# A change to a kernel

A Trainium2 kernel in raw Bass. Each change is traced through the code before it is run; then its result is given, and at the end why.

## The inputs

From the reference program:

~~~python
D_MODEL = 1024
BATCH = 1
SEQ = 512
DEPTH = 1
DEC_BATCH = 8
DEC_SEQ = 4
PAST_LEN = 1024
PAGE_SIZE = 128
D_CONV = D_MODEL // 2
CONV_GROUPS = 8
CONV_W = 3
N_HEADS = 4
HEAD_DK = 64
HEAD_DV = 2 * HEAD_DK
D_ATTN = N_HEADS * HEAD_DV
D_MIX = D_CONV + D_ATTN
D_IN = 3 * D_CONV + 3 * D_ATTN
N_MEM = 256
MEM_HEADS = 4
MEM_DH = D_MODEL // MEM_HEADS
D_FF = 2816
FFN_W = 3
REL_BUCKETS = 32
REL_MAX_EXACT = 16
REL_MAX_DIST = 128
Q_BLOCK = 128
EPS = 1e-6
NEG = -1e30
kernel_name = "hymba_conv_diffattn_decoder_step"
~~~

The reference program's inputs, by name, type and shape:

~~~text
x_prompt: float32 [1, 512, 1024]
x_sample: float32 [8, 4, 1024]
mem_prompt: float32 [1, 256, 1024]
cache_k: float32 [1, 80, 128, 4, 128]
cache_v: float32 [1, 80, 128, 4, 128]
page_table: int32 [8, 8]
state_conv_mix: float32 [1, 8, 2, 512]
state_conv_ffn: float32 [1, 8, 2, 5632]
cache_mem_k: float32 [1, 8, 256, 4, 256]
cache_mem_v: float32 [1, 8, 256, 4, 256]
rel_bias: float32 [32, 4]
norm_mix_w: float32 [1, 1024]
w_in: float32 [1, 1024, 3072]
conv_mix_w: float32 [1, 3, 512]
conv_mix_b: float32 [1, 512]
lambda_q1: float32 [1, 64]
lambda_k1: float32 [1, 64]
lambda_q2: float32 [1, 64]
lambda_k2: float32 [1, 64]
subln_w: float32 [1, 128]
w_out: float32 [1, 1024, 1024]
norm_cross_w: float32 [1, 1024]
norm_mem_w: float32 [1, 1024]
w_cq: float32 [1, 1024, 1024]
w_ckv: float32 [1, 1024, 2048]
w_co: float32 [1, 1024, 1024]
norm_ffn_w: float32 [1, 1024]
w_up: float32 [1, 1024, 5632]
conv_ffn_w: float32 [1, 3, 5632]
conv_ffn_b: float32 [1, 5632]
w_down: float32 [1, 2816, 1024]
norm_final_w: float32 [1024]
~~~

## The kernel

This version passes the check below. Parts that the changes do not touch are left out, as marked.

~~~python
from contextlib import ExitStack
import numpy as np
import concourse.bass as bass
from concourse import mybir
F32 = mybir.dt.float32
F32R = mybir.dt.float32r
I32 = mybir.dt.int32
ALU = mybir.AluOpType
ACT = mybir.ActivationFunctionType
AX = mybir.AxisListType
P = 128
D_MODEL, SEQ, DEC_BATCH, DEC_SEQ, PAST, PAGE = 1024, 512, 8, 4, 1024, 128
D_CONV, HEADS, DK, DV, N_MEM, D_FF, BUCKETS = 512, 4, 64, 128, 256, 2816, 32
MEM_DH = D_MODEL // HEADS
EPS, NEG = 1e-6, -1e30
LAM_INIT = 0.2
KT = D_MODEL // P
CT = D_CONV // P
FT = D_FF // P
HALF_P, HALF_S = SEQ // 2, DEC_BATCH * DEC_SEQ // 2
HALF = HALF_P + HALF_S
TOK = 2 * HALF
BLOCK = [0, P, HALF + HALF_S, HALF + HALF_S + P]
NPAGES = PAST // PAGE
GROUPS, GB = 2, 4
SELF_UNITS = SEQ // P * HEADS
FFN_GROUPS = [range(0, 4), range(4, 8), range(8, 12), range(12, 16), range(16, 22)]
PAIRED = list(range(5, 20, 2))
DIST = 384
W_RING, W_HI_RING = 4, 3
C_PAGE_RING = 8
VEC_ROWS = 5 * KT + 3 * CT + CT + 1
V_MIX, V_CROSS, V_MEM, V_FFN, V_FINAL = 0, KT, 2 * KT, 3 * KT, 4 * KT
V_CW, V_CB, V_SUB = 5 * KT, 5 * KT + 3 * CT, 5 * KT + 4 * CT
def bucket_onehot():
    import math
    m = np.zeros((BUCKETS + 1, DIST), np.float32)
    for col in range(DIST):
        n = col - (P - 1)
        if n < 0:
            m[BUCKETS, col] = 1.0
            continue
        big = 16 + int(np.float32(np.log(np.float32(max(n, 1) / 16.0))) / np.float32(math.log(8.0)) * 16) if n >= 16 else n
        m[min(big, BUCKETS - 1), col] = 1.0
    return m
def row_columns():
    m = np.zeros((P, 5), np.float32)
    for r in range(P):
        if r % 32 < 16:
            m[r, (r % 32) // DEC_SEQ] = 1.0
        else:
            m[r, 4] = 1.0
    return m
OUT_AND_KEYS = [("out", n) for n in range(5)]
OUT_AND_KEYS += [("mem", 0), ("out", 5), ("mem", 1), ("out", 6), ("mem", 2), ("out", 7)]
OUT_AND_KEYS += [("mem", n) for n in range(3, KT)]
LAST_DOWN = f"down{len(FFN_GROUPS) - 1}"
def beside_of(i):
    g = next(g for g, group in enumerate(FFN_GROUPS) if i in group)
    j = i - FFN_GROUPS[g][0]
    return [(f"down{g - 1}", "add", n) for n in (2 * j, 2 * j + 1)] if g and j < 4 else []
def make_ffn_order():
    order = []
    for group in FFN_GROUPS:
        for i in group:
            beside = beside_of(i)
            if i in PAIRED:
                q = PAIRED.index(i)
                order += [("prod", q, r) for r in (1, 2)] + beside[:1] + [("prod", q, r) for r in (5, 6)]
                order += beside[1:] + [("prod", q, r) for r in (7, 3, 4)]
            else:
                order += [("up", "gate", i), ("up", "up", i)] + beside
    return order + [(LAST_DOWN, "add", n) for n in range(KT)]
FFN_ORDER = make_ffn_order()
def make_tiles():
    tiles = []
    def add(phase, kind, i, weight, row0, rows, col):
        tiles.append(dict(phase=phase, kind=kind, i=i, weight=weight, row0=row0, kt=rows // P,
                          col=col, first=all(w["phase"] != phase for w in tiles), n=len(tiles)))
# ... lines 80 to 86 left out
        for j, kind in ((1, "gc"), (2, "u"), (0, "gb")):
# ... lines 88 to 96 left out
    for phase, kind, i in FFN_ORDER:
# ... lines 98 to 105 left out
TILES = make_tiles()
TILE = {(t["phase"], t["kind"], t["i"]): t["n"] for t in TILES}
FIRST_BY_HALF, AFTER_IN = TILE["in", "gb", 0], TILE["out", "add", 0]
BY_HALF = range(FIRST_BY_HALF, AFTER_IN)
VALUES = range(TILE["mem", "value", 0], TILE["mem", "value", KT - 1] + 1)
FFN_FIRST = TILE[FFN_ORDER[0]]
PRODUCTS = [(q, r) for phase, q, r in FFN_ORDER if phase == "prod"]
BY_ACT, BY_DVE = (1, 5, 6, 4), (2, 7, 3)
def make_schedule():
    s = []
    def tile(phase, kind, i):
        s.append(("tile", TILE[phase, kind, i]))
    first, second, third = (TILE["in", "q", h] for h in range(3))
    s += [("apply", "in", 0)] + [("first_split", n, 0, 2) for n in (first, second, third)]
# ... lines 120 to 132 left out
    s += [("near",), ("q_blocks",), ("new_bias",)]
    def keys(g, kq):
        return [("k_score", g, kq, h) for h in range(HEADS)]
    beside = [keys(0, kq) for kq in range(4)]
# ... lines 137 to 148 left out
    for t, step in ((1, ("conv", 0, 2)), (2, ("mix", 0)), (3, ("mix_lo", 0)), (4, ("s_scale", 1)), (5, ("s_turn", 1)), (6, ("conv", 1, 2)),
                    (8, ("mix", 1)), (8, ("p_lo", 0)), (9, ("mix_lo", 1)),
                    (12, ("conv", 2, 2)), (14, ("mix", 2)), (15, ("mix_lo", 2))):
        behind_scores[t].insert(0, step)
    for t, step in ((10, ("s_out", 0)), (11, ("s_out", 1)), (12, ("p_out", 1)), (15, ("p_out", 2))):
# ... lines 154 to 161 left out
        for step in steps:
# ... lines 163 to 173 left out
    def split_due():
        while parts_due:
            s.append(("split_hi", parts_due.pop()))
# ... lines 177 to 223 left out
        tile("cq", "cq", n)
# ... lines 225 to 271 left out
    def split_next(n):
        return [("w_hi", n + 2)] if n + 2 < len(TILES) else [], [("w_lo", n + 2)] if n + 2 < len(TILES) else []
    s.append(("pair_load", 0))
    at = 0
    for j, (phase, kind, n) in enumerate(FFN_ORDER):
# ... lines 277 to 294 left out
        hi, lo = split_next(f)
# ... lines 296 to 337 left out
        hi, lo = split_next(f)
# ... lines 339 to 344 left out
SCHEDULE = make_schedule()
HALVED = {step[1] for step in SCHEDULE if step[0] == "half_tile"}
PARTS = {n: sum(step[:2] == ("part", n) for step in SCHEDULE) for n in range(len(TILES))}
FILLS = {
# ... lines 349 to 355 left out
LAST_CUT = (0, HALF, TOK)
Y_PARTS = [(0, 4), (4, 7), (7, KT)]
def number_fills():
    count = dict(S0=0, S1=0, Y0=0, SB=0, T0=0, T1=0)
    out, held = [], {}
    def use(slot):
        count[slot] += 1
        return slot, count[slot] - 1
    for step in SCHEDULE:
        kind = step[0]
# ... lines 366 to 383 left out
        if kind in ("s_new", "s_norm", "s_rows"):
            uses = [held["s", step[1]]]
        if kind in ("s_out", "p_out"):
            held["out"] = use("T0" if step == ("p_out", 0) else "SB")
        if kind in ("s_out", "s_lo", "p_out", "p_lo"):
# ... lines 389 to 393 left out
        if kind in ("p_norm", "p_scale"):
# ... lines 395 to 414 left out
NUMBERED = number_fills()
PAGE_GROUPS = [(step[1], "k" if step[0] == "k_score" else "v", step[2]) for step in SCHEDULE
               if (step[0] == "k_score" and step[3] == 0) or step[0] == "s_pv"]
PAGE_AREA = [0, 1, 2, 0, 1, 2, 0, 1] + [0, 1] * 4
PAGE_TURN = [PAGE_AREA[:j].count(area) for j, area in enumerate(PAGE_AREA)]
PAGE_LATER = [next((k for k in range(j + 1, len(PAGE_AREA)) if PAGE_AREA[k] == area), None)
              for j, area in enumerate(PAGE_AREA)]
def page_place(n):
    return PAGE_AREA[n // (2 * GB)], n % (2 * GB), PAGE_TURN[n // (2 * GB)]
def self_page(g, cache, kq, b, pg):
    first = PAGE_GROUPS.index((g, cache, kq)) * 2 * GB
    return first + (pg * GB + b if cache == "v" else 2 * b + pg)
def cross_page(g, cache, kt, b):
    return ((g * 2 + (cache == "v")) * 2 + kt) * GB + b
def build(nc, t):
    ctx = ExitStack()
    with ctx:
        sems = {}
        def sem(name):
            if name not in sems:
                sems[name] = ctx.enter_context(nc.semaphore(name))
            return sems[name]
        def sb(name, shape, dtype=F32, stack=ctx, side=None):
            return stack.enter_context(nc.sbuf_tensor(name, shape, dtype, side=side))
# ... lines 439 to 444 left out
        a_hi = sb("a_hi", [P, KT, TOK], F32R)
        a_lo = sb("a_lo", [P, KT, TOK], F32R)
# ... lines 447 to 452 left out
        sub_w = sb("sub_w", [P, 1])
        rstd = sb("rstd", [P, TOK])[:, :]
        rstd_tok = sb("rstd_tok", [P, 5])
        norms_rows = ExitStack()
        norm_area = sb("norm_area", [P, 7 * TOK], F32, norms_rows)
        norms_rows.close()
        pair_raw = ExitStack()
        t_hi = sb("t_hi", [P, 3, 4, P], F32R, pair_raw)
        pair_low = ExitStack()
        t_lo = sb("t_lo", [P, 3, 4, P], F32R, pair_low)
        pair_low.close()
        t_raw = sb("t_raw", [P, 3, 4, P], F32, pair_raw)
        pair_raw.close()
        sb("norm_rows", [P, 5 * TOK])
        split_sums = sb("split_sums", [P, 2, TOK], F32R)
        def lend(area, start, shape):
            n = int(np.prod(shape))
            v = area[:, start:start + n]
            if len(shape) == 1:
                return v
            names = " ".join(f"d{i}" for i in range(len(shape)))
            return v.rearrange(f"p ({names}) -> p {names}", **{f"d{i}": m for i, m in enumerate(shape)})
# ... lines 475 to 489 left out
        c_keys_hi = sb("c_keys_hi", [P, HEADS * 2, SEQ], F32R, right, "right")
        c_keys_lo = sb("c_keys_lo", [P, HEADS * 2, SEQ], F32R, right, "right")
# ... lines 492 to 529 left out
        near_s_raw = o_sb[:, 0:P + DEC_SEQ]
        dist_vec = s_keys[:, 0:12, :].rearrange("p a b -> p (a b)")
        two = ExitStack()
        queries = ExitStack()
        qc_t = sb("qc_t", [P, KT, TOK], F32, queries)
        queries.close()
        mv_parts = sb("mv_parts", [P, 2, 4 * TOK], F32R, two)
        mv_split = [[lend(mv_parts[:, part, :], 1024 * j, (2, 512)) for j in range(2)] for part in range(2)]
        mk_t = sb("mk_t", [P, KT, N_MEM], F32, two)
        mv_tok = sb("mv_tok", [P, 2, D_MODEL], F32, two)
        qc_rows = sb("qc_rows", [P, KT, DEC_BATCH, 32], F32, two)
        c_pages = sb("c_pages", [P, C_PAGE_RING, D_MODEL], F32, two)
        c_small = sb("c_small", [P, 32], F32, two)
        two.close()
        xw = t_raw[:, :, :, :].rearrange("p a b c -> p (a b c)")[:, 0:2 * TOK].rearrange("p (a b) -> p a b", a=2)
        CONV = SEQ + 6 * DEC_BATCH
# ... lines 546 to 565 left out
        proj = [ctx.enter_context(nc.psum_tensor(f"proj{i}", [P, 2, 512], F32)) for i in range(2)]
        score = ctx.enter_context(nc.psum_tensor("score", [P, 2, 512], F32))
        bank = {"S0": score[:, 0, :], "S1": score[:, 1, :], "Y0": proj[1][:, 0, :], "SB": proj[1][:, 1, :]}
        THIRD = TILE["in", "q", 2]
        def tile_banks(n):
            return score if n == THIRD else proj[n % 2]
        unit_bank = [proj[0][:, 0, 0:HALF], proj[0][:, 1, 0:HALF], proj[1][:, 0, 0:HALF]]
        for name in ("T0", "T1"):
            bank[name] = ctx.enter_context(nc.psum_tensor(name, [P, 512], F32))[:, :]
# ... lines 575 to 577 left out
        tile_done = sem("tile_done")
        tile_out = [sem("tile_out0"), sem("tile_out1")]
# ... lines 580 to 583 left out
        def page(n):
            area, at, _ = page_place(n)
            if area > 0:
                return (pages, more_pages)[area - 1][:, at * HEADS * DV:(at + 1) * HEADS * DV]
            rows = early_pages[at // GB][:, CT:KT, :].rearrange("p a b -> p (a b)")
            return rows[:, at % GB * HEADS * DV:(at % GB + 1) * HEADS * DV]
        def wait_page(eng, n):
            area, at, turn = page_place(n)
            eng.wait_ge(sem(f"slot_landed{area}_{at}"), 16 * (turn + 1))
        def wait_cross_page(eng, n):
            eng.wait_ge(sem(f"slot_landed0_{n % C_PAGE_RING}"), 16 * (PAGE_AREA.count(0) + n // C_PAGE_RING + 1))
        def wait_full(eng, use):
            eng.wait_ge(full[use[0]], use[1] + 1)
        def wait_empty(eng, use):
            if use[1] > 0:
                eng.wait_ge(free[use[0]], use[1])
        def wait_taken(eng, slot, n):
            eng.wait_ge(free[slot], n + 1)
        def wait_tile_out(eng, n):
            if n in VALUES:
                eng.wait_ge(sem("mv_out"), 2 * ((n - VALUES.start) // 4 + 1))
            elif n in BY_HALF:
                eng.wait_ge(part_out, 2 * (n - FIRST_BY_HALF) + 2)
            else:
                gone = sum(len(tiles) for tiles in (BY_HALF, VALUES) if n >= tiles.stop)
                eng.wait_ge(tile_out[n % 2], (n - gone) // 2 + 1)
        def wait_product(eng, q, r):
            eng.wait_ge(part_done, len(BY_HALF) + PRODUCTS.index((q, r)) + 1)
        def wait_pair_out(eng, q, r):
            if r in BY_ACT:
                eng.wait_ge(sem("pair_copied"), len(BY_ACT) * q + BY_ACT.index(r) + 1)
            else:
                eng.wait_ge(part_out, 2 * len(BY_HALF) + len(BY_DVE) * q + BY_DVE.index(r) + 1)
        def wait_pair_lo(eng, q, part):
            eng.wait_ge(sem("pair_lo"), 3 * q + (0, 2, 1).index(part) + 1)
        def wait_up_in(eng, i, j):
            eng.wait_ge(sem("up_in"), 2 * i + 1 + j)
            if i in PAIRED:
                eng.wait_ge(sem("pair_scaled"), 2 * PAIRED.index(i) + j + 1)
            else:
                wait_tile_out(eng, TILE["up", ("gate", "up")[j], i])
        def wait_acts_free(eng, i):
            if i < KT:
                eng.wait_ge(tile_done, TILE["co", "add", KT - 1] + 1)
            else:
                g = next(g for g, group in enumerate(FFN_GROUPS) if i - KT in group)
                eng.wait_ge(tile_done, TILE[f"down{g}", "add", KT - 1] + 1)
        def pair_bank(q, r):
            return "T0" if r == 2 else "T1" if r in (3, 5) else ("S0", "S1")[q % 2]
        def free_dims(ap, start, dims):
            return bass.AP(ap.tensor, ap.offset + start, [list(ap.ap[0])] + [list(d) for d in dims])
        def prompt(ap):
            return free_dims(ap, 0, [(HALF + HALF_S, 2), (1, HALF_P)])
        def samples(ap):
            return ap[:, HALF_P:HALF + HALF_S].rearrange("p (a b q) -> p a b q", a=2, q=DEC_SEQ)
        def prompt_of(banks):
            return free_dims(banks, 0, [(512 + HALF_S, 2), (1, HALF_P)])
        def samples_of(banks):
            return free_dims(banks, HALF_P, [(512 - HALF_P, 2), (DEC_SEQ, GB), (1, DEC_SEQ)])
        def sums_of(u, heads=None):
            area = small[:, 56:64] if u // HEADS % 2 == 0 else small[:, 64:72]
            h = u % HEADS
            return area[:, h:h + 5:4] if heads is None else area[:, 0:heads]
        def halves(ap):
            return ap.rearrange("p (a b) -> p a b", a=2)
        def by_half(ap):
            return ap.rearrange("p (a b) -> p a b", a=2)
        def seqs(ap, lo, hi):
            return ap[:, :, lo:hi].rearrange("p (a b) q -> p a b q", a=2)
        def block_cols(ap, k, i):
            if i < 4:
                return ap[:, k, BLOCK[i]:BLOCK[i] + P]
            return ap[:, k, HALF_P:HALF + HALF_S]
        def head_rows(name, j_step, j0, n):
            return free_dims(bank[name], j0, [(j_step, n), (32, GB), (1, DEC_SEQ)])
        split = {"in": (a_hi, a_lo), "out": (b_hi, b_lo), "mem": (a_hi, a_lo), "cq": (c_hi, c_lo),
                 "co": (a_hi, a_lo), "up": (d_hi, d_lo)}
        for g in range(len(FFN_GROUPS)):
            split[f"down{g}"] = (a_hi, a_lo)
        IN_LAST, OUT_LAST = TILE["in", "gb", CT - 1], TILE["out", "add", KT - 1]
        MEM_FIRST, CQ_LAST, CO_FIRST = TILE["mem", "mem", 0], TILE["cq", "cq", KT - 1], TILE["co", "add", 0]
        norms = [s[1] for s in SCHEDULE if s[0] == "norm"] + ["final"]
        norm_w = {"in": V_MIX, "mem": V_MEM, "cq": V_CROSS, "up": V_FFN, "final": V_FINAL}
        LATE_NORMS = ["mem"]
# ... lines 668 to 670 left out
        LAST = len(TILES) - 1
        block = ctx.enter_context(nc.Block())
        @block.sync
        def _(sp):
            def load_weights(n):
                if n >= len(TILES):
                    return
                w = TILES[n]
                if n >= W_RING:
                    sp.wait_ge(tile_done, n - W_RING + 1)
                if w["kind"] == "value":
                    sp.dma_start(w_raw[:, n % W_RING, :, :], t["w_cv"][w["i"]]).then_inc(w_loaded[n % W_RING], 16)
                    return
                k0 = w["row0"] // P
                sp.dma_start(w_raw[:, n % W_RING, 0:w["kt"], :], t[w["weight"]][w["col"] // P, :, k0:k0 + w["kt"], :]
                             ).then_inc(w_loaded[n % W_RING], 16)
            def load_rows(n, k0, k1, loaded):
                sp.dma_start(w_raw[:, n, k0:k1, :], t["w_in"][TILES[n]["col"] // P, :, k0:k1, :]).then_inc(loaded, 16)
            page_at = {}
            def read_table(g, kq):
                for b in range(GB):
                    for pg in range(2):
                        slot = (4 * g + b) * NPAGES + 2 * kq + pg
                        page_at[g, kq, b, pg] = sp.value_load(page_ids[0:1, slot:slot + 1], min_val=0,
                                                              max_val=t["cache_k"].shape[0] - 1)
# ... lines 696 to 767 left out
                        sp.wait_ge(sem("mk_saved"), 16)
# ... lines 769 to 814 left out
            def query_rows(h):
                wait_tile_out(pool, TILE["in", "q", h])
                for c in range(2):
                    rows = slice(DK * c, DK * c + DK)
                    lo = 16 * c + 4 * h
                    if h or c:
                        pool.wait_ge(sem("q_rows_ready"), 2 * h + c)
                    pool.tensor_copy(seqs(q_rows[rows, h, :, :], lo, lo + 4), samples(q_t[rows, h, :])
                                     ).then_inc(sem("q_rows_ready"), 1)
# ... lines 824 to 870 left out
                    wait_tile_out(pool, TILE["mem", "mem", KT - 2])
                    wait_tile_out(pool, TILE["mem", "mem", KT - 1])
# ... lines 873 to 885 left out
                        wait_tile_out(pool, TILE["cq", "cq", d])
                        lo = 4 * (d // 2)
                        pool.tensor_copy(seqs(qc_rows[:, d, :, :], lo, lo + 4), samples(qc_t[:, d, :])
                                         ).then_inc(sem("qc_rows_ready"), 1)
# ... lines 890 to 892 left out
                    pool.wait_ge(sem("mk_saved"), 16)
# ... lines 894 to 915 left out
        def _(pe):
# ... lines 917 to 1049 left out
            def turn(use, parts):
                wait_empty(pe, use)
                for src, col in parts:
                    rows = src.shape[0]
                    width = int(np.prod(src.shape[1:]))
                    mm = pe.transpose(bank[use[0]][0:width, col:col + rows], src, ident[0:rows, 0:rows])
                mm.then_inc(full[use[0]], 1)
            for step, uses, latest in NUMBERED:
# ... lines 1058 to 1199 left out
                    turn(uses[0], [(o_blk[:, h * P:(h + 1) * P], h * P) for h in range(HEADS)])
                elif kind == "c_score":
                    hp, i = step[1:]
                    if i == 0:
                        for d in range(4 * hp + 2, 4 * hp + 4):
                            wait_tile_out(pe, TILE["cq", "cq", d])
                    wait_empty(pe, uses[0])
                    for h2 in range(2):
                        for d in range(2):
                            mm = pe.matmul(bank["S1"][:, h2 * N_MEM:(h2 + 1) * N_MEM],
                                           block_cols(qc_t, 2 * (2 * hp + h2) + d, i),
                                           mk_t[:, 2 * (2 * hp + h2) + d, :], start=(d == 0), stop=(d == 1))
                    mm.then_inc(full["S1"], 1)
                elif kind == "c_turn":
                    hp, i = step[1:]
                    v = 4 * hp + i
                    pe.wait_ge(sem("unit_prob"), SELF_UNITS + v + 1)
                    turn(uses[0], [(c_exp[:, v % 2, h2, kt * P:(kt + 1) * P], (2 * h2 + kt) * P)
# ... lines 1218 to 1235 left out
                        pe.wait_ge(sem("qc_rows_ready"), KT)
# ... lines 1237 to 1278 left out
                elif kind == "final":
                    wait_empty(pe, uses[0])
                    wait_pair_out(pe, len(PAIRED) - 1, 4)
                    pe.wait_ge(sem("sums_added"), KT * norms.index("final") + KT - 1)
                    cols = slice(LAST_CUT[arg], LAST_CUT[arg + 1])
                    out = bank[uses[0][0]][:, 0:cols.stop - cols.start]
                    pe.matmul(out, ones[:, :].bitcast(F32), sums[:, cols], start=True, stop=False)
                    pe.wait_ge(sem("last_squared"), arg + 1)
                    pe.matmul(out, ones[:, :].bitcast(F32), square[:, 1, cols], start=False, stop=True).then_inc(full[uses[0][0]], 1)
        @block.scalar
        def _(act):
            chain = [0]
            squares = [0]
            def done(ins):
                chain[0] += 1
                ins.then_inc(sem("act_step"), 1)
                act.wait_ge(sem("act_step"), chain[0])
            def split_hi(n):
                if n >= len(TILES):
                    return
                kt = TILES[n]["kt"]
                act.wait_ge(w_loaded[n % W_RING], 16 * (n // W_RING + 1))
                if n >= W_HI_RING:
                    act.wait_ge(tile_done, n - W_HI_RING + 1)
                act.activation(w_hi[:, n % W_HI_RING, 0:kt, :], w_raw[:, n % W_RING, 0:kt, :],
                               ACT.Copy).then_inc(w_hi_ready, 1)
            def rstd_of(out, in_, width_scale):
                done(act.activation(out, in_, ACT.Ln, bias=eps[0:out.shape[0], 0:1], scale=width_scale))
                return act.activation(out, out, ACT.Exp, scale=-0.5)
            act.dma_start(page_ids[:, :], t["page_table"].rearrange("(o b) n -> o (b n)", o=1)).then_inc(sem("ids_loaded"), 16)
            act.preload_act_table_set("natural_log_exp_and_others")
            act.wait_ge(sem("set_up"), 2)
            act.activation(ones[:, :], norm_area[:, 0:P], ACT.Copy).then_inc(sem("ones_set"), 1)
            for step, uses, latest in NUMBERED:
                kind, arg = step[0], step[1] if len(step) > 1 else None
# ... lines 1314 to 1319 left out
                elif kind == "first_split":
# ... lines 1321 to 1323 left out
                    if arg >= W_HI_RING:
                        act.wait_ge(tile_done, arg - W_HI_RING + 1)
                    act.activation(w_hi[:, arg % W_HI_RING, k0:k1, :], w_raw[:, arg, k0:k1, :], ACT.Copy
                                   ).then_inc(sem("w_first_hi") if part else w_hi_ready, 1)
# ... lines 1328 to 1349 left out
                elif kind == "sum_split":
                    m = norms.index(arg)
                    width = N_MEM if arg == "mem" else TOK
                    act.wait_ge(sem("sums_added"), KT * (m + 1))
                    act.activation(split_sums[:, 1, 0:width], sums[:, 0:width], ACT.Copy).then_inc(sem("sums_hi"), 1)
                elif kind == "norm":
                    act.wait_ge(sem("set_up"), 3)
# ... lines 1357 to 1367 left out
                elif kind == "apply":
                    k, w = step[2], vec[:, norm_w[arg] + step[2]:norm_w[arg] + step[2] + 1]
                    if arg == "final":
                        act.activation(x[:, k, :], x[:, k, :], ACT.Copy, scale=w).then_inc(ready["final"], 1)
                    elif arg != "mem":
                        if arg == "cq":
                            act.wait_ge(tile_done, OUT_LAST + 1)
                            wait_tile_out(act, TILE["out", "add", k])
                        if arg == "in":
                            act.wait_ge(sem("vec_loaded"), 16)
                            act.wait_ge(sem(f"x_loaded{k // 2}" if k else "x_first_loaded"), 16)
                        if arg == "up":
                            act.wait_ge(tile_done, CO_FIRST + 1)
                            wait_tile_out(act, TILE["co", "add", k])
                        act.activation(split[arg][0][:, k, :], x[:, k, :], ACT.Copy, scale=w
# ... lines 1383 to 1407 left out
                                   ).then_inc(sem("mix_first_tap"), 1)
                elif kind == "mix":
                    act.wait_ge(sem("mix_done"), arg + 1)
                    act.activation(b_hi[:, arg, :], mixed, ACT.Copy).then_inc(sem("mixed_hi"), 1)
                elif kind == "w_hi":
                    split_hi(arg)
                elif kind == "tile":
                    if arg in BY_HALF or arg >= FFN_FIRST:
                        continue
                    if arg + 2 > THIRD + 1:
                        split_hi(arg + 2)
                    w = TILES[arg]
                    out = proj[arg % 2][:, :, :]
                    if w["kind"] not in ("mem", "value"):
                        continue
                    part, quarter = divmod(arg - VALUES.start, 4)
                    if w["kind"] == "value" and quarter < 3:
                        continue
                    act.wait_ge(tile_done, arg + 1)
                    if w["kind"] == "value":
                        for rows in range(2):
                            act.activation(mv_tok[:, rows, part * 512:(part + 1) * 512], proj[part][:, rows, :], ACT.Copy
                                           ).then_inc(sem("mv_out"), 1)
                    if w["kind"] == "mem":
                        if w["i"] == 0:
                            act.wait_ge(sem("k_saved"), 16 * HEADS)
                            act.wait_ge(sem("v_saved"), 32)
                            act.wait_ge(sem("mix_saved"), 16)
                        act.activation(mk_t[:, w["i"], :], out[:, 0, 0:N_MEM], ACT.Copy).then_inc(tile_out[arg % 2], 1)
                elif kind == "v_out":
                    wait_full(act, uses[1])
# ... lines 1439 to 1444 left out
                elif kind == "s_norm":
                    wait_full(act, uses[0])
                    src, out = bank[uses[0][0]], o_sbs[1]
                    if arg == 0:
                        act.activation(o_sbs[0], src, ACT.Copy).then_inc(free[uses[0][0]], 1)
                        wait_taken(act, *uses[0])
                        src = o_sbs[0]
# ... lines 1452 to 1523 left out
                                   ).then_inc(sem("c_keys_hi"), 1)
# ... lines 1525 to 1527 left out
                    act.wait_ge(sem("qc_rows_ready"), KT)
# ... lines 1529 to 1571 left out
                elif kind == "blend_lo":
                    act.wait_ge(sem("blend_raw"), arg + 1)
                    act.activation(e_hi[:, arg, :, :], e_raw[:, arg, :, :], ACT.Copy).then_inc(sem("blend_hi"), 1)
                elif kind == "pair_hi":
                    q, part = step[1:]
# ... lines 1577 to 1582 left out
                    src, dst = (t_raw[:, :, :, :], t_hi[:, :, :, :]) if part == 2 else (p_raw[:, part, :, :], p_hi[:, part, :, :])
                    act.activation(dst, src, ACT.Copy).then_inc(sem("pair_hi"), 1)
                elif kind == "pair_out" and step[2] in BY_ACT:
                    q, r = step[1:]
# ... lines 1587 to 1589 left out
                    j, cols = int(r in (5, 6)), slice(0, HALF) if r in (1, 6) else slice(HALF, TOK)
                    act.activation(y_pair[:, j, cols], bank[pair_bank(q, r)][:, 0:HALF], ACT.Copy).then_inc(sem("pair_copied"), 1)
                elif kind == "last_half" and step[2]:
                    cols = slice(LAST_CUT[arg], LAST_CUT[arg + 1])
                    act.wait_ge(sem("last_out"), arg + 1)
                    if arg == 0:
                        act.wait_ge(sem("sums_added"), KT * norms.index("final") + KT - 2)
                    act.activation(square[:, 1, cols], x[:, KT - 1, cols], ACT.Square).then_inc(sem("last_squared"), 1)
                elif kind == "final":
# ... lines 1599 to 1605 left out
        def _(dve):
            chain = [0]
            squares = [0]
            def done(ins):
                chain[0] += 1
                ins.then_inc(sem("dve_step"), 1)
                dve.wait_ge(sem("dve_step"), chain[0])
            def side(ins):
                chain[0] += 1
                ins.then_inc(sem("dve_step"), 1)
            def settle():
                dve.wait_ge(sem("dve_step"), chain[0])
            def split_lo(n):
                if n >= len(TILES):
                    return
                kt = TILES[n]["kt"]
                dve.wait_ge(w_hi_ready, n + 1)
                dve.tensor_tensor(w_lo[:, n % W_RING, 0:kt, :], w_raw[:, n % W_RING, 0:kt, :],
                                  w_hi[:, n % W_HI_RING, 0:kt, :].bitcast(F32), ALU.subtract).then_inc(w_lo_ready, 1)
            def conv3(pads, outs, cols):
                w = cols[0:3]
                (pp, ps), (op, os) = pads, outs
                side(dve.scalar_tensor_tensor(out=op, in0=by_half(pp[:, 1:1 + SEQ]), scalar=w[1], in1=op,
                                              op0=ALU.mult, op1=ALU.add))
                done(dve.scalar_tensor_tensor(out=os, in0=seqs(ps, 1, 5), scalar=w[1], in1=os,
                                              op0=ALU.mult, op1=ALU.add))
                side(dve.scalar_tensor_tensor(out=op, in0=by_half(pp[:, 2:2 + SEQ]), scalar=w[2], in1=op,
                                              op0=ALU.mult, op1=ALU.add))
                return dve.scalar_tensor_tensor(out=os, in0=seqs(ps, 2, 6), scalar=w[2], in1=os,
                                                op0=ALU.mult, op1=ALU.add)
            for step, uses, latest in NUMBERED:
# ... lines 1637 to 1686 left out
                elif kind == "apply" and arg in LATE_NORMS:
                    m, mem, k = LATE_NORMS.index(arg), arg == "mem", step[2]
                    if k == 0:
                        dve.wait_ge(sem("rstd_ready"), {"mem": 3, "cq": 5}[arg])
                        if arg == "mem":
                            dve.wait_ge(sem("mixer_ready"), CT)
                            dve.wait_ge(tile_done, IN_LAST + 1)
                        if arg == "cq":
                            dve.wait_ge(tile_done, OUT_LAST + 1)
                    def low(k):
                        dve.wait_ge(sem("normed_hi"), KT * m + k + 1)
                        hi, lo = split[arg]
                        dve.tensor_tensor(lo[:, k, cols], normed[:, k % 3, cols], hi[:, k, cols].bitcast(F32),
                                          ALU.subtract).then_inc(ready[arg], 1)
                    cols = slice(0, N_MEM if mem else TOK)
                    if k >= 3:
# ... lines 1703 to 1710 left out
                elif kind == "near":
                    dve.wait_ge(sem("near_loaded"), 16 * (1 + DEC_SEQ))
                    far = near_raw[:, :, 2 * P - 1:2 * P]
                    dve.tensor_tensor(near[:, :, :], near_raw[:, :, ::-1], free_dims(far, 0, [(2 * P, HEADS), (0, 2 * P)]),
                                      ALU.subtract).then_inc(sem("near_ready"), 1)
                    dve.tensor_copy(near_s[:, :], near_s_raw[:, ::-1]).then_inc(sem("near_ready"), 1)
                elif kind == "split_lo":
                    split_lo(arg)
                elif kind == "unit":
                    w, half = TILES[arg], step[2]
                    dve.wait_ge(tile_done if half else part_done, arg + 1 if half else arg - FIRST_BY_HALF + 1)
                    cols = slice(half * HALF, (half + 1) * HALF)
                    out = unit_bank[(2 * (arg - FIRST_BY_HALF) + half) % 3]
# ... lines 1724 to 1736 left out
                    else:
                        dve.tensor_tensor(gates[:, 0, cols], out, rstd2[:, cols], ALU.mult).then_inc(part_out, 1)
                elif kind == "tile" and (arg in BY_HALF or arg >= FFN_FIRST):
                    continue
                elif kind == "w_lo":
                    split_lo(arg)
                elif kind == "add":
                    out, held = proj[arg % 2], halves(x[:, TILES[arg]["i"], :])
                    dve.wait_ge(tile_done, arg + 1)
                    dve.tensor_tensor(held, out[:, :, 0:HALF], held, ALU.add).then_inc(tile_out[arg % 2], 1)
                elif kind == "up_in":
                    i, j = step[1:]
                    pad = up_pad[:, j, i % 2, :]
# ... lines 1750 to 1763 left out
                    else:
                        n = TILE["up", ("gate", "up")[j], i]
                        dve.wait_ge(tile_done, n + 1)
                        mine, few, taken = prompt_of(proj[n % 2][:, :, :]), samples_of(proj[n % 2][:, :, :]), tile_out[n % 2]
                    dve.tensor_tensor(by_half(pad[:, 2:2 + SEQ]), mine, prompt(rstd), ALU.mult).then_inc(sem("up_in"), 1)
# ... lines 1769 to 1814 left out
                    settle()
                    side(dve.tensor_tensor(b12, b22, b12, ALU.subtract))
                    done(dve.tensor_tensor(t_raw[:, 1, :, :], t_raw[:, 0, :, :], b22, ALU.subtract))
                    dve.tensor_tensor(t_raw[:, 2, :, :], t_raw[:, 1, :, :], b21, ALU.add).then_inc(sem("sums_made"), 1)
                elif kind == "pair_split":
                    q, part = step[1:]
                    dve.wait_ge(sem("pair_hi"), 3 * q + (0, 2, 1).index(part) + 1)
                    dve.wait_ge(sem("sums_made"), q + 1)
                    if part == 2:
                        dst, raw, hi = t_lo[:, :, :, :], t_raw[:, :, :, :], t_hi[:, :, :, :]
                    else:
                        dst, raw, hi = p_lo[:, part, :, :], p_raw[:, part, :, :], p_hi[:, part, :, :]
                    dve.tensor_tensor(dst, raw, hi.bitcast(F32), ALU.subtract).then_inc(sem("pair_lo"), 1)
                elif kind == "pair_out" and step[2] in BY_DVE:
                    q, r = step[1:]
                    wait_product(dve, q, r)
                    wait_pair_out(dve, q, {2: 1, 3: 6, 7: 5}[r])
                    held = y_pair[:, 0 if r == 2 else 1, slice(HALF, TOK) if r == 7 else slice(0, HALF)]
                    dve.tensor_tensor(held, bank[pair_bank(q, r)][:, 0:HALF], held, ALU.add).then_inc(part_out, 1)
                elif kind == "tile":
                    w = TILES[arg]
# ... lines 1836 to 1838 left out
                    if w["kind"] == "add":
                        dve.wait_ge(tile_done, arg + 1)
                        dve.tensor_tensor(halves(x[:, w["i"], :]), out[:, :, 0:HALF], halves(x[:, w["i"], :]), ALU.add
                                          ).then_inc(tile_out[arg % 2], 1)
                    if w["phase"] in ("in", "cq"):
                        if arg == TILE["in", "q", 0]:
                            dve.wait_ge(sem("rstd_ready"), 2)
                        if arg == TILE["cq", "cq", 0]:
                            dve.wait_ge(sem("rstd_ready"), 5)
                        dve.wait_ge(tile_done, arg + 1)
                    if w["kind"] == "q":
                        dve.scalar_tensor_tensor(out=halves(q_t[:, w["i"], :]), in0=out[:, :, 0:HALF], scalar=DK ** -0.5,
                                                 in1=halves(rstd), op0=ALU.mult, op1=ALU.mult).then_inc(tile_out[arg % 2], 1)
                    if w["kind"] == "cq":
                        dve.scalar_tensor_tensor(out=halves(qc_t[:, w["i"], :]), in0=out[:, :, 0:HALF],
                                                 scalar=MEM_DH ** -0.5, in1=halves(rstd), op0=ALU.mult, op1=ALU.mult
                                                 ).then_inc(tile_out[arg % 2], 1)
                    if w["kind"] in ("k", "v"):
                        dst = k_t[:, w["i"], :] if w["kind"] == "k" else gates[:, w["i"] % 2, :]
                        dve.tensor_tensor(halves(dst), out[:, :, 0:HALF], halves(rstd), ALU.mult
                                          ).then_inc(tile_out[arg % 2], 1)
                    if w["kind"] == "gc":
                        dve.wait_ge(sem("rstd2_ready"), 1)
                        dve.tensor_tensor(halves(gates[:, 0, :]), out[:, :, 0:HALF], halves(rstd2), ALU.mult
# ... lines 1863 to 2016 left out
                    dve.wait_ge(sem("c_keys_hi"), 4 * hp + i + 1)
# ... lines 2018 to 2072 left out
_OUTS = [("y", (P, KT, TOK)), ("k", (P, HEADS, TOK)), ("v_prompt", (1, 1, SEQ, HEADS, DV)),
         ("v_sample", (1, DEC_BATCH, DEC_SEQ, HEADS, DV)), ("conv_mix", (P, CT, 18)), ("conv_ffn", (P, 2 * FT, 18)),
         ("mem_k", (P, KT, N_MEM)), ("mem_v", (1, 1, N_MEM, HEADS, MEM_DH))]
def rows(a):
    return np.ascontiguousarray(a.transpose(2, 1, 0)).reshape(a.shape[2], -1)
def returned(got):
    def both(name):
        a = rows(got[name])
        prompt = np.concatenate([a[:HALF_P], a[HALF_P + 2 * HALF_S:]])
        return prompt, np.ascontiguousarray(a[HALF_P:HALF_P + 2 * HALF_S])
    (yp, ys), (kp, ks) = both("y"), both("k")
    mix, ffn = rows(got["conv_mix"]), rows(got["conv_ffn"])
    return (yp.reshape(1, SEQ, D_MODEL), ys.reshape(DEC_BATCH, DEC_SEQ, D_MODEL), kp.reshape(1, 1, SEQ, HEADS, 2 * DK),
            got["v_prompt"], ks.reshape(1, DEC_BATCH, DEC_SEQ, HEADS, 2 * DK), got["v_sample"],
            mix[:2].reshape(1, 1, 2, D_CONV), mix[2:].reshape(1, DEC_BATCH, 2, D_CONV),
            ffn[:2].reshape(1, 1, 2, 2 * D_FF), ffn[2:].reshape(1, DEC_BATCH, 2, 2 * D_FF),
            rows(got["mem_k"]).reshape(1, 1, N_MEM, HEADS, MEM_DH), got["mem_v"])
def columns(*rows):
    return np.concatenate([np.reshape(r, (-1, P)) for r in rows]).T
# ... lines 2092 to 2113 left out
def kernel(**inputs):
# ... lines 2115 to 2122 left out
    for name, a in given.items():
        arrays[f"in_{name}"] = a
        t[name] = nc.dram_tensor(f"in_{name}", a.shape, mybir.dt.from_np(a.dtype), kind="ExternalInput").ap()
    for name, shape in _OUTS:
        t[f"out_{name}"] = nc.dram_tensor(f"out_{name}", shape, F32, kind="ExternalOutput").ap()
    t["scratch_bias"] = nc.dram_tensor("scratch_bias", (HEADS, DIST), F32, kind="Internal").ap()
# ... lines 2129 to 2132 left out
~~~

## The check

Each version is built for the chip and then run in the instruction-level simulator with its race detector on. The run must end, and the outputs must be finite and agree with the reference within bounds. A version can fail by a data race, a semaphore race, a deadlock, NaN or inf, wrong values, a read of memory that it has not written, or a refusal by the build. The simulator fills memory that was never written with NaN and refuses most reads of bytes that still belong to an earlier tile.

## Change 1, to the kernel above

~~~diff
--- before.py
+++ after.py
@@ -110,6 +110,7 @@
 VALUES = range(TILE["mem", "value", 0], TILE["mem", "value", KT - 1] + 1)
 FFN_FIRST = TILE[FFN_ORDER[0]]
 PRODUCTS = [(q, r) for phase, q, r in FFN_ORDER if phase == "prod"]
+MK_LO = (5, KT + 2)
 BY_ACT, BY_DVE = (1, 5, 6, 4), (2, 7, 3)
 def make_schedule():
     s = []
@@ -456,6 +457,9 @@
         norms_rows = ExitStack()
         norm_area = sb("norm_area", [P, 7 * TOK], F32, norms_rows)
         norms_rows.close()
+        norms_rows = ExitStack()
+        norm_split = sb("norm_split", [P, 7 * TOK], F32R, norms_rows)
+        norms_rows.close()
         pair_raw = ExitStack()
         t_hi = sb("t_hi", [P, 3, 4, P], F32R, pair_raw)
         pair_low = ExitStack()
@@ -533,8 +537,14 @@
         queries = ExitStack()
         qc_t = sb("qc_t", [P, KT, TOK], F32, queries)
         queries.close()
+        queries = ExitStack()
+        qc_lo = sb("qc_lo", [P, KT, TOK], F32R, queries)
+        queries.close()
         mv_parts = sb("mv_parts", [P, 2, 4 * TOK], F32R, two)
         mv_split = [[lend(mv_parts[:, part, :], 1024 * j, (2, 512)) for j in range(2)] for part in range(2)]
+        keys = ExitStack()
+        mk_lo = sb("mk_lo", [P, KT, N_MEM], F32R, keys)
+        keys.close()
         mk_t = sb("mk_t", [P, KT, N_MEM], F32, two)
         mv_tok = sb("mv_tok", [P, 2, D_MODEL], F32, two)
         qc_rows = sb("qc_rows", [P, KT, DEC_BATCH, 32], F32, two)
@@ -615,7 +625,7 @@
             else:
                 eng.wait_ge(part_out, 2 * len(BY_HALF) + len(BY_DVE) * q + BY_DVE.index(r) + 1)
         def wait_pair_lo(eng, q, part):
-            eng.wait_ge(sem("pair_lo"), 3 * q + (0, 2, 1).index(part) + 1)
+            eng.wait_ge(sem("pair_lo"), KT + 2 + 3 * q + (0, 2, 1).index(part) + 1)
         def wait_up_in(eng, i, j):
             eng.wait_ge(sem("up_in"), 2 * i + 1 + j)
             if i in PAIRED:
@@ -654,6 +664,15 @@
             if i < 4:
                 return ap[:, k, BLOCK[i]:BLOCK[i] + P]
             return ap[:, k, HALF_P:HALF + HALF_S]
+        def qc_hi(d, half):
+            return (a_hi, a_lo)[half][:, d, HALF + HALF_S:TOK]
+        def mk_hi(d):
+            if d < 4:
+                return norm_split[:, 2560 + d * N_MEM:2560 + (d + 1) * N_MEM].rearrange("p (a b) -> p a b", b=P)
+            at = 4 + 2 * (d % 2)
+            return (c_keys_hi, c_keys_lo)[d // 2 - 2][:, at:at + 2, 3 * P:4 * P]
+        def by_pages(ap):
+            return ap.rearrange("p (a b) -> p a b", b=P)
         def head_rows(name, j_step, j0, n):
             return free_dims(bank[name], j0, [(j_step, n), (32, GB), (1, DEC_SEQ)])
         split = {"in": (a_hi, a_lo), "out": (b_hi, b_lo), "mem": (a_hi, a_lo), "cq": (c_hi, c_lo),
@@ -1203,12 +1222,16 @@
                     if i == 0:
                         for d in range(4 * hp + 2, 4 * hp + 4):
                             wait_tile_out(pe, TILE["cq", "cq", d])
+                        pe.wait_ge(sem("pair_lo"), (MK_LO[0], MK_LO[1])[hp])
                     wait_empty(pe, uses[0])
                     for h2 in range(2):
+                        out = by_pages(bank["S1"][:, h2 * N_MEM:(h2 + 1) * N_MEM])
                         for d in range(2):
-                            mm = pe.matmul(bank["S1"][:, h2 * N_MEM:(h2 + 1) * N_MEM],
-                                           block_cols(qc_t, 2 * (2 * hp + h2) + d, i),
-                                           mk_t[:, 2 * (2 * hp + h2) + d, :], start=(d == 0), stop=(d == 1))
+                            n = 2 * (2 * hp + h2) + d
+                            q_h, q_l = qc_hi(n, i // 2)[:, (i % 2) * P:(i % 2 + 1) * P], block_cols(qc_lo, n, i)
+                            pe.matmul(out, q_h, mk_hi(n), start=(d == 0), stop=False)
+                            pe.matmul(out, q_h, by_pages(mk_lo[:, n, :]), start=False, stop=False)
+                            mm = pe.matmul(out, q_l, mk_hi(n), start=False, stop=(d == 1))
                     mm.then_inc(full["S1"], 1)
                 elif kind == "c_turn":
                     hp, i = step[1:]
@@ -1302,6 +1325,21 @@
                     act.wait_ge(tile_done, n - W_HI_RING + 1)
                 act.activation(w_hi[:, n % W_HI_RING, 0:kt, :], w_raw[:, n % W_RING, 0:kt, :],
                                ACT.Copy).then_inc(w_hi_ready, 1)
+            def query_hi(d):
+                wait_tile_out(act, TILE["cq", "cq", d])
+                for half in range(2):
+                    hi = act.activation(qc_hi(d, half), qc_t[:, d, half * (HALF + HALF_S):half * (HALF + HALF_S) + HALF_P], ACT.Copy)
+                hi.then_inc(sem("pair_hi"), 1)
+            def keys_hi(part):
+                wait_tile_out(act, TILE["mem", "mem", KT - 1])
+                if part:
+                    act.wait_ge(tile_done, TILE["cq", "cq", KT - 1] + 1)
+                    for d in range(4, KT):
+                        hi = act.activation(mk_hi(d), by_pages(mk_t[:, d, :]), ACT.Copy)
+                else:
+                    hi = act.activation(norm_split[:, 2560:2560 + 4 * N_MEM].rearrange("p (a b) -> p a b", b=N_MEM),
+                                        mk_t[:, 0:4, :], ACT.Copy)
+                hi.then_inc(sem("pair_hi"), 1)
             def rstd_of(out, in_, width_scale):
                 done(act.activation(out, in_, ACT.Ln, bias=eps[0:out.shape[0], 0:1], scale=width_scale))
                 return act.activation(out, out, ACT.Exp, scale=-0.5)
@@ -1411,11 +1449,19 @@
                     act.activation(b_hi[:, arg, :], mixed, ACT.Copy).then_inc(sem("mixed_hi"), 1)
                 elif kind == "w_hi":
                     split_hi(arg)
+                elif kind == "cq_blocks":
+                    query_hi(KT - 1)
+                    keys_hi(1)
                 elif kind == "tile":
                     if arg in BY_HALF or arg >= FFN_FIRST:
                         continue
                     if arg + 2 > THIRD + 1:
                         split_hi(arg + 2)
+                    if TILES[arg]["kind"] == "cq":
+                        if TILES[arg]["i"]:
+                            query_hi(TILES[arg]["i"] - 1)
+                        else:
+                            keys_hi(0)
                     w = TILES[arg]
                     out = proj[arg % 2][:, :, :]
                     if w["kind"] not in ("mem", "value"):
@@ -1615,6 +1661,23 @@
                 ins.then_inc(sem("dve_step"), 1)
             def settle():
                 dve.wait_ge(sem("dve_step"), chain[0])
+            def query_lo(d):
+                dve.wait_ge(sem("pair_hi"), d + 2)
+                for half in range(2):
+                    cols = slice(half * (HALF + HALF_S), half * (HALF + HALF_S) + HALF_P)
+                    lo = dve.tensor_tensor(qc_lo[:, d, cols], qc_t[:, d, cols], qc_hi(d, half).bitcast(F32), ALU.subtract)
+                lo.then_inc(sem("pair_lo"), 1)
+            def keys_lo(part):
+                dve.wait_ge(sem("mk_saved"), 16)
+                dve.wait_ge(sem("pair_hi"), (1, KT + 2)[part])
+                if part:
+                    for d in range(4, KT):
+                        lo = dve.tensor_tensor(by_pages(mk_lo[:, d, :]), by_pages(mk_t[:, d, :]), mk_hi(d).bitcast(F32),
+                                               ALU.subtract)
+                else:
+                    held = norm_split[:, 2560:2560 + 4 * N_MEM].rearrange("p (a b) -> p a b", b=N_MEM)
+                    lo = dve.tensor_tensor(mk_lo[:, 0:4, :], mk_t[:, 0:4, :], held.bitcast(F32), ALU.subtract)
+                lo.then_inc(sem("pair_lo"), 1)
             def split_lo(n):
                 if n >= len(TILES):
                     return
@@ -1740,6 +1803,9 @@
                     continue
                 elif kind == "w_lo":
                     split_lo(arg)
+                elif kind == "cq_blocks":
+                    query_lo(KT - 1)
+                    keys_lo(1)
                 elif kind == "add":
                     out, held = proj[arg % 2], halves(x[:, TILES[arg]["i"], :])
                     dve.wait_ge(tile_done, arg + 1)
@@ -1818,7 +1884,7 @@
                     dve.tensor_tensor(t_raw[:, 2, :, :], t_raw[:, 1, :, :], b21, ALU.add).then_inc(sem("sums_made"), 1)
                 elif kind == "pair_split":
                     q, part = step[1:]
-                    dve.wait_ge(sem("pair_hi"), 3 * q + (0, 2, 1).index(part) + 1)
+                    dve.wait_ge(sem("pair_hi"), KT + 2 + 3 * q + (0, 2, 1).index(part) + 1)
                     dve.wait_ge(sem("sums_made"), q + 1)
                     if part == 2:
                         dst, raw, hi = t_lo[:, :, :, :], t_raw[:, :, :, :], t_hi[:, :, :, :]
@@ -1853,6 +1919,10 @@
                         dve.scalar_tensor_tensor(out=halves(qc_t[:, w["i"], :]), in0=out[:, :, 0:HALF],
                                                  scalar=MEM_DH ** -0.5, in1=halves(rstd), op0=ALU.mult, op1=ALU.mult
                                                  ).then_inc(tile_out[arg % 2], 1)
+                        if w["i"]:
+                            query_lo(w["i"] - 1)
+                        if w["i"] == 3:
+                            keys_lo(0)
                     if w["kind"] in ("k", "v"):
                         dst = k_t[:, w["i"], :] if w["kind"] == "k" else gates[:, w["i"] % 2, :]
                         dve.tensor_tensor(halves(dst), out[:, :, 0:HALF], halves(rstd), ALU.mult
~~~

### Trace

1. The diff, in order.
 - `MK_LO = (5, KT + 2)` = (5, 10): thresholds on `pair_lo`.
 - `norm_split`: an F32R name of 7*544 = 3808 floats, opened where `norm_area` was closed.
 - `qc_lo`, opened where `qc_t` was closed; `mk_lo`, closed just before `mk_t` opens.
 - `wait_pair_lo` and the DVE `pair_split` wait: shifted by KT + 2 = 10.
 - `qc_hi`, `mk_hi`, `by_pages`: views into `a_hi`/`a_lo`, `norm_split`, `c_keys_hi`/`c_keys_lo`.
 - PE `c_score`: one new wait, three F32R matmuls in place of one F32 matmul.
 - ACT: `query_hi`, `keys_hi`, called at cq tiles and at `cq_blocks`, incrementing `pair_hi`.
 - DVE: `query_lo`, `keys_lo` at the same steps, incrementing `pair_lo`.

2. Addresses of the aliases. `queries.close()` returns the left stack to its base, so `qc_lo` lies on `qc_t`, both [P, 8, 544] of 4 bytes. `mv_parts` is 2*2176 floats = 17408 bytes, as large as `qc_t`, and `mk_lo` starts behind it, exactly where `mk_t` starts once `keys` is closed. Both are [P, 8, 256]. The low parts are therefore made in place, with the same element order, and SBUF use does not grow.

3. `pair_hi` on ACT. At cq tile 0, `keys_hi(0)` gives 1. At cq tile 1, `query_hi(0)` gives 2; at tile 4, `query_hi(3)` gives 5; at tile 7, `query_hi(6)` gives 8. `cq_blocks` gives 9 for `query_hi(7)` and 10 for `keys_hi(1)`. DVE waits `d + 2`: 2 for d=0, 5 for d=3, 9 for d=7. `keys_lo` waits 1 and 10. Each number names exactly its producer.

4. `pair_lo` on DVE. Tile 1: query 0 gives 1. Tile 2: query 1 gives 2. Tile 3: query 2 gives 3, then `keys_lo(0)` gives 4. Tile 4: query 3 gives 5. Tiles 5 to 7 give 6, 7, 8; `cq_blocks` gives 9 and 10. `c_score` with hp=0 uses n = 0..3, so queries 0..3 and keys part 0, all in at 5. With hp=1 it uses n = 4..7 and waits for 10. The later pair counts begin at 11 and both printed waits carry +10. Direct waits on these semaphores in left-out lines (`product`, the pair loads) are not visible.

5. Can the in-place write destroy something still wanted? `query_lo` covers columns 0..255 and 288..543; samples are 256..287, and Pool copies only `samples(qc_t[:, d, :])`. ACT reads the two prompt ranges before the `pair_hi` increment that DVE awaits. DVE's own earlier write of `qc_t` is ordered too, since ACT waited on `wait_tile_out` for it. `c_score` has i = 0..3 (`v = 4 * hp + i`), so it never needs block 4. For keys, DVE waits `mk_saved` 16 and `pair_hi`, so the save and ACT's read are finished. Nothing printed reads `mk_t` afterwards except the replaced matmul.

6. `keys_hi(0)` waits only for mem tile 7, of one parity. All `mk_t` copies are ACT's own, and tile 6 was issued before 7; the Trainium skill states that ScalarE and VectorE queues are strict FIFO, and the awaited copy is the last of that engine's eight. The increments on only the last instruction of a loop rest on the same point. In-order completion is taken from the FIFO description, not from an explicit sentence about completion.

7. `a_hi`/`a_lo` columns 288..543. The mem phase uses columns 0:N_MEM = 0..255 only, so memory tiles still running do not touch them. The "in" tiles were finished long before (`IN_LAST`). The next writer is the "co" activation. `qc_hi(d, 0)` holds blocks 0 and 1, `qc_hi(d, 1)` blocks 2 and 3. If unit (0,2) writes its output into columns 288..415, it overwrites the highs of blocks 0 and 2 in rows 0..3, both already consumed by their scores. Unit (0,3) does likewise with blocks 1 and 3. That use is consistent; the output lines themselves are left out.

8. `mk_hi` for d = 4..7 gives `c_keys_hi` rows 4:6 and 6:8, then `c_keys_lo` rows 4:6 and 6:8, columns 384..511: four disjoint [P, 2, 128] pieces. `keys_hi(1)` waits for `tile_done` of cq tile 7, which retires cq's operands. The counter `4 * hp + i + 1` on `c_keys_hi` fits a unit-by-unit fill, whose last unit (1,3) would take rows 4:8 and columns 384..511, after its own score. The filling lines are left out.

9. `mk_hi` for d < 4 is `norm_split` 2560..3583. `norm_rows` is 0..2719, `split_sums` 2720..3807, and `xw` (from `t_raw` at 1536) spans 1536..2623. Question: is `split_sums` for norm "cq" still being read when ACT reaches tile cq 0, or `xw` still in use? ACT takes both `sum_split` and `norm` in schedule order, and its norm step follows PE's sum. Where these stand relative to tile cq 0, and who uses `xw`, lies in left-out lines. Printed lines neither order it explicitly nor show a conflict, so this stays the weakest place.

10. The matmuls. Per h2 and d: hi*hi, hi*lo, lo*hi. `start` falls on the first of d=0, `stop` on the last of d=1. The second h2 group starts after the first is complete in the same bank; the Trainium skill's PSUM page says `first_mm` clears bits and not data, so the first 256 columns survive. Output [128, 2, 128] matches moving [P, 2, 128]; stationary is 128 wide. All operands are F32R, written under F32R names by ACT or DVE. The dropped lo*lo term is tiny.

11. Deadlock. At cq tile i, ACT first does `split_hi(arg + 2)`, then waits for the evacuation of i-1; DVE evacuates tile i, then waits for the high of i-1, which depends on that earlier evacuation and on the waits ahead of it on ACT, none of them for tile i. No cycle. PE at hp=0 needs DVE's cq tile 4 step, hence PE's cq tile 4 before `c_score`; with the scores behind the cq tiles, this holds. The exact schedule is left out, as is the point where `mk_saved` is started, though it follows the mem tiles.

12. DVE operands all start at partition 0, so the skill's hang with two SBUF inputs in different quadrants does not arise.

13. Weighing. Counts, shapes, accumulation and in-place ranges agree throughout. The riskiest new access is ACT's write of `norm_split` 2560..3583 at tile cq 0 over `split_sums` and the tail of `xw`; nothing printed shows an unordered user, and ACT's own `norm` step is what would close it. If anything fails, a data race there is likeliest. The forecast is a pass.

Verdict before the run: it passes the check (chance of passing: 69 in 100).

### Result

The version passed the check. It also gave the right result on a Trainium2 chip.

## Why change 1 passed

A near version failed with a data race:

~~~text
RaceCondition: Single-core race (core 0)
WRITE(qc_lo) without proper synchronization with prior op READ(qc_t) which is Pool instruction #51, but this WRITE is only synchronized with Pool instructions through #41.
Prior Instruction I-1583 :  PL TensorCopy wait:S[tile_out0]>=16 out=[dt.float32@qc_rows_set:[[2048, 128], [32, 8], [1, 4]]] in=[dt.float32@qc_t_set+256:[[4352, 128], [1, 32]]]  update:S[qc_rows_ready]++1
Current Instruction I-11525 : DVE TensorTensor out=[dt.float32r@qc_lo_set+272:[[4352, 128], [1, 256]]] in=[dt.float32@qc_t_set+272:[[4352, 128], [1, 256]], dt.float32@a_lo_set+256:[[4352, 128], [1, 256]]] op=AluOpType.subtract  update:S[pair_lo]++1
~~~

From that version to this one:

~~~diff
--- before.py
+++ after.py
@@ -666,5 +666,5 @@
             return ap[:, k, HALF_P:HALF + HALF_S]
         def qc_hi(d, half):
-            return (a_hi, a_lo)[half][:, d, N_MEM:N_MEM + HALF_P]
+            return (a_hi, a_lo)[half][:, d, HALF + HALF_S:TOK]
         def mk_hi(d):
             if d < 4:
@@ -1329,5 +1329,5 @@
                 wait_tile_out(act, TILE["cq", "cq", d])
                 for half in range(2):
-                    hi = act.activation(qc_hi(d, half), qc_t[:, d, half * HALF:half * HALF + HALF_P], ACT.Copy)
+                    hi = act.activation(qc_hi(d, half), qc_t[:, d, half * (HALF + HALF_S):half * (HALF + HALF_S) + HALF_P], ACT.Copy)
                 hi.then_inc(sem("pair_hi"), 1)
             def keys_hi(part):
@@ -1450,5 +1450,5 @@
                 elif kind == "w_hi":
                     split_hi(arg)
-                elif step == ("c_score", 0, 0):
+                elif kind == "cq_blocks":
                     query_hi(KT - 1)
                     keys_hi(1)
@@ -1665,5 +1665,5 @@
                 dve.wait_ge(sem("pair_hi"), d + 2)
                 for half in range(2):
-                    cols = slice(half * HALF, half * HALF + HALF_P)
+                    cols = slice(half * (HALF + HALF_S), half * (HALF + HALF_S) + HALF_P)
                     lo = dve.tensor_tensor(qc_lo[:, d, cols], qc_t[:, d, cols], qc_hi(d, half).bitcast(F32), ALU.subtract)
                 lo.then_inc(sem("pair_lo"), 1)
@@ -1804,5 +1804,5 @@
                 elif kind == "w_lo":
                     split_lo(arg)
-                elif step == ("c_score", 0, 0):
+                elif kind == "cq_blocks":
                     query_lo(KT - 1)
                     keys_lo(1)
~~~

The easiest break is the in-place write of the query low parts. `qc_lo` lies on `qc_t`, and Pool still copies `samples(qc_t[:, d, :])`, columns 256..287, into `qc_rows` while DVE runs `query_lo`. Nothing printed makes DVE wait for that copy. The line that keeps it right is `cols = slice(half * (HALF + HALF_S), half * (HALF + HALF_S) + HALF_P)`, giving columns 0..255 and 288..543, disjoint from the samples.

The near version had `slice(half * HALF, half * HALF + HALF_P)`: for half 1, 272..527. Its message shows I-11525 writing `qc_lo_set+272`, 256 wide, against Pool's I-1583 reading `qc_t_set+256`, 32 wide. They share columns 272..287 of d = 0, and the write was synchronized with Pool only through #41, not #51. `query_hi` carried the same start, so it moves with it; its read alone would not race with Pool's read.

The new start also matches `BLOCK`, whose third block begins at 288. With 272 the second half's highs would be 16 columns off and 528..543 would be missed (not run past the race). The rule, that an in-place writer must avoid or wait for another engine's reads, comes from the message; the architecture page of the Trainium skill likewise says engines are ordered only by semaphores.

The trace in hindsight. The forecast was right. Step 5 decided it: it put DVE's writes at columns 0..255 and 288..543 and Pool's read at 256..287, which is exactly the separation the near version lacked. The counts hold on recount: `pair_hi` and `pair_lo` both stand at 10 after `cq_blocks`, before the pair steps add to them, with `pair_lo` at 4 after `keys_lo(0)` and 5 after `query_lo(3)`.

Steps 7, 8, 9 and 11 rested partly on left-out lines. Step 13 ranked the `norm_split` write as riskiest, with the `norm` step only guessed as its guard. The pass settles the doubts about `norm_split`, the `c_keys_hi` rows and deadlock for the simulator; the chip run gave the right result.

To carry over. When a low part is written in place over its source, list every other engine's reads of that source by column range, and check that each is disjoint from the write or waited for; with prompt and sample columns interleaved, compute the start of the second half from the block table.
